# A change to a kernel

A Trainium2 kernel in Tile. Each change is traced through the code before it is run; then its result is given, and at the end why.

## The inputs

From the reference program:

~~~python
D_MODEL = 2048
BATCH = 1
SEQ = 256
DEPTH = 1
DEC_BATCH = 8
DEC_SEQ = 1
PAST_LEN = 1024
PAGE_SIZE = 128
MEM_LEN = 256
CHUNK = 128
G_GROUPS = 8
G_WIDTH = 768
G_GDIM = G_WIDTH // G_GROUPS
SWA_HEADS = 12
SWA_KV = 4
SWA_HD = 64
SWA_WIDTH = SWA_HEADS * SWA_HD
SWA_KV_WIDTH = SWA_KV * SWA_HD
WINDOW = 128
QBLOCK = 128
MEM_HEADS = 4
MEM_HD = 128
MEM_WIDTH = MEM_HEADS * MEM_HD
N_BRANCH = 3
D_FF = 5632
CONV_W = 3
EPS = 1e-6
N_IN = 2 * G_WIDTH + SWA_WIDTH + 2 * SWA_KV_WIDTH + MEM_WIDTH + N_BRANCH * D_MODEL
kernel_name = 'hybrid_gmlp_swa_mem_convffn_step'
_drawn_inputs = setup_inputs
def setup_inputs(seed: int = 0) -> dict:
    key = jax.random.key(seed)
    ks = jax.random.split(key, 32)
    def nrm(k, shape, scale):
        return jax.random.normal(k, shape, jnp.float32) * scale
    win_buf = min(WINDOW, PAST_LEN)
    return {
        'x_prompt': nrm(ks[0], (BATCH, SEQ, D_MODEL), 1.0),
        'x_sample': nrm(ks[1], (DEC_BATCH, DEC_SEQ, D_MODEL), 1.0),
        'cache_swa_k': nrm(ks[2], (DEPTH, DEC_BATCH, win_buf, SWA_KV, SWA_HD), 1.0),
        'cache_swa_v': nrm(ks[3], (DEPTH, DEC_BATCH, win_buf, SWA_KV, SWA_HD), 1.0),
        'cache_mem_k': nrm(ks[4], (DEPTH, DEC_BATCH, MEM_LEN, MEM_HEADS, MEM_HD), 1.0),
        'cache_mem_v': nrm(ks[5], (DEPTH, DEC_BATCH, MEM_LEN, MEM_HEADS, MEM_HD), 1.0),
        'state_conv': nrm(ks[6], (DEPTH, DEC_BATCH, CONV_W - 1, 2 * D_FF), 1.0),
        'mem_prompt': nrm(ks[7], (BATCH, MEM_LEN, D_MODEL), 1.0),
        'norm_mix_g': 1.0 + nrm(ks[8], (DEPTH, D_MODEL), 0.02),
        'w_in': nrm(ks[9], (DEPTH, D_MODEL, N_IN), D_MODEL ** -0.5),
        'gmlp_norm_g': 1.0 + nrm(ks[10], (DEPTH, G_WIDTH), 0.02),
        'gmlp_ws': nrm(ks[11], (DEPTH, G_GROUPS, CHUNK, CHUNK), 0.5 * CHUNK ** -0.5),
        'gmlp_bs': 1.0 + nrm(ks[12], (DEPTH, G_GROUPS, CHUNK), 0.02),
        'attn_sinks': nrm(ks[13], (DEPTH, SWA_HEADS), 0.5),
        'mem_norm_g': 1.0 + nrm(ks[14], (DEPTH, D_MODEL), 0.02),
        'w_mem_kv': nrm(ks[15], (DEPTH, D_MODEL, 2 * MEM_WIDTH), D_MODEL ** -0.5),
        'w_br_g': nrm(ks[16], (DEPTH, G_WIDTH, D_MODEL), G_WIDTH ** -0.5),
        'w_br_a': nrm(ks[17], (DEPTH, SWA_WIDTH, D_MODEL), SWA_WIDTH ** -0.5),
        'w_br_m': nrm(ks[18], (DEPTH, MEM_WIDTH, D_MODEL), MEM_WIDTH ** -0.5),
        'w_out': nrm(ks[19], (DEPTH, D_MODEL, D_MODEL), D_MODEL ** -0.5),
        'norm_ffn_g': 1.0 + nrm(ks[20], (DEPTH, D_MODEL), 0.02),
        'w_up': nrm(ks[21], (DEPTH, D_MODEL, 2 * D_FF), D_MODEL ** -0.5),
        'conv_w': nrm(ks[22], (DEPTH, CONV_W, 2 * D_FF), CONV_W ** -0.5),
        'conv_b': nrm(ks[23], (DEPTH, 2 * D_FF), 0.02),
        'w_down': nrm(ks[24], (DEPTH, D_FF, D_MODEL), D_FF ** -0.5),
        'final_norm_g': 1.0 + nrm(ks[25], (D_MODEL,), 0.02),
    }
def setup_inputs(seed=0):
    import zlib
    import numpy as np
    out = dict(_drawn_inputs(seed))
    spreads = {}
    factors = {'norm_mix_g': 2.766,
     'gmlp_norm_g': 21.27,
     'gmlp_bs': 21.907,
     'attn_sinks': 49.456,
     'mem_norm_g': 21.352,
     'norm_ffn_g': 8.039,
     'conv_b': 10.993,
     'final_norm_g': 20.107,
     'cache_mem_k': 5.028,
     'cache_mem_v': 4.705}
    for name, (base, spread) in spreads.items():
        noise = np.random.default_rng([zlib.crc32(name.encode()), seed]).standard_normal(out[name].shape)
        drawn = base * np.exp(spread * noise) if base else spread * noise
        out[name] = jnp.asarray(drawn.astype(out[name].dtype))
    for name, factor in factors.items():
        out[name] = (out[name] * factor).astype(out[name].dtype)
    return out
~~~

## The kernel

This version passes the check below. Parts that the changes do not touch are left out, as marked.

~~~python
import math
from contextlib import ExitStack
import concourse.bass as bass
import concourse.tile as tile
from concourse import mybir
from concourse.masks import make_identity
from concourse._compat import with_exitstack
F32 = mybir.dt.float32
F32R = mybir.dt.float32r
BF16 = mybir.dt.bfloat16
AF = mybir.ActivationFunctionType
ALU = mybir.AluOpType
AX = mybir.AxisListType
PSUM = bass.MemoryType.PSUM
D = 2048
NP = 256
NS = 8
NT = NP + NS
KB = D // 128
FF = 5632
FB = FF // 128
EPS = 1e-6
# ... lines 23 to 30 left out
class InOrder:
    def __init__(self, tc, eng):
        self.tc, self.eng, self.prev = tc, eng, None
    def __getattr__(self, name):
        f = getattr(self.eng, name)
        def call(*a, **k):
            r = f(*a, **k)
            if self.prev is not None:
# ... lines 39 to 45 left out
def body(ctx, tc, x_prompt, x_sample, cache_swa_k, cache_swa_v, cache_mem_k, cache_mem_v, state_conv,
         mem_prompt, norm_mix_g, w_in, gmlp_norm_g, gmlp_ws, gmlp_bs, attn_sinks, mem_norm_g, w_mem_kv,
         w_br_g, w_br_a, w_br_m, w_out, norm_ffn_g, w_up, conv_w, conv_b, w_down, final_norm_g,
         slope_col,
         y_prompt, y_sample, o_kp, o_vp, o_ks, o_vs, o_mk, o_mv, o_gp, o_gs, o_cp, o_cs):
    nc = tc.nc
    V, S, T, Y, G = (InOrder(tc, e) for e in (nc.vector, nc.scalar, nc.tensor, nc.sync, nc.gpsimd))
    add_, mul_, sub_ = ALU.add, ALU.mult, ALU.subtract
    cst = ctx.enter_context(tc.tile_pool(name="cst", bufs=1))
    res = ctx.enter_context(tc.tile_pool(name="res", bufs=1))
    wp = ctx.enter_context(tc.tile_pool(name="wp", bufs=3))
    sm = ctx.enter_context(tc.tile_pool(name="sm", bufs=4))
    psA = ctx.enter_context(tc.tile_pool(name="psA", bufs=4, space=PSUM))
    psM = ctx.enter_context(tc.tile_pool(name="psM", bufs=4, space=PSUM))
    def acc_t(name="acc"):
        return psA.tile([128, 512], F32, name=name, tag="acc")
    def mis_t(name="mis"):
        return psM.tile([128, 512], F32, name=name, tag="mis")
    TL = {}
    clock = [0]
    def at(slot, fn):
        assert slot > clock[0], (slot, clock[0])
        TL.setdefault(slot, []).append(fn)
    def later(n, fn):
        at(clock[0] + n, fn)
    def pump():
        clock[0] += 1
        for fn in TL.pop(clock[0], ()):
            fn()
    def drain():
        while TL:
            pump()
    def inv_sqrt(dst, v, shape):
        y = sm.tile(shape, F32, name="rs_y", tag="rs_y%d" % shape[1], bufs=2)
        t = sm.tile(shape, F32, name="rs_t", tag="rs_t%d" % shape[1], bufs=2)
        def a():
            S.activation(y, v, AF.Sqrt)
        def b():
            V.reciprocal(y, y)
            V.scalar_tensor_tensor(out=t, in0=y, scalar=-0.5, in1=y, op0=mul_, op1=mul_)
# ... lines 86 to 126 stand in the diff
    xhi = res.tile([128, KB, NT], F32R, name="xhi", tag="xhi")
    xlo = res.tile([128, KB, NT], F32R, name="xlo", tag="xlo")
    gT = cst.tile([128, 64], F32, name="gT")
    cvT = cst.tile([128, 4, 88], F32, name="cvT")
    r_bc = cst.tile([128, NT], F32, name="r_bc")
# ... lines 132 to 192 stand in the diff
    def gains():
        tp = mis_t("gtp")
        T.transpose(out=tp[:, 0:48], in_=grow, identity=ident[:48, :48])
        V.tensor_copy(gT[:, 16:64], tp[:, 0:48])
# ... lines 197 to 203 stand in the diff
        los = [wp.tile([128, 512], F32R, name="wlo", tag="wlo", bufs=6) for _ in range(2)]
        vs = []
        for j in range(2):
            v = (raw[:, j, :n], his[j][:, :n], los[j][:, :n])
            if pairs:
                v = (v[0].rearrange("p (h i d) -> p h i d", h=2, i=3),) + tuple(
                    x.rearrange("p (i h d) -> p h i d", h=2, i=3) for x in v[1:])
            vs.append(v)
        for r, h, l in vs:
# ... lines 213 to 218 stand in the diff
        ws, nxt, pos = {}, 0, 0
        for i, (sp, fn) in enumerate(items):
            if sp is None:
                fn()
                continue
# ... lines 224 to 237 stand in the diff
            fn(ws.pop(i))
# ... lines 239 to 245 stand in the diff
                if pre:
                    pre(kc)
# ... lines 248 to 261 stand in the diff
                        mid(kc)
                    pump()
            return mm
        for kc in range(nkb // 2):
            items.append(((lambda raw, kc=kc: load(raw, kc), 128 * nm, pairs), chunk(kc)))
    def wload(w, c0, n, r0=0):
        def load(raw, kc):
            a = r0 + 256 * kc
            Y.dma_start(raw[:, :, :n], w[a:a + 256, c0:c0 + n].rearrange("(j p) n -> p j n", p=128))
        return load
    def r_evac(name, b0, f=None):
        def evac(m, ps):
            if f is None:
                V.tensor_tensor(R[name][:, b0 + m, :], ps, r_bc, op=mul_)
            else:
                V.scalar_tensor_tensor(out=R[name][:, b0 + m, :], in0=ps, scalar=f, in1=r_bc, op0=mul_, op1=mul_)
        return evac
    win = w_in[0]
    def xab():
        return xhi, xlo
    def f6(name, dt=F32):
        R[name] = R["mix"].tile([128, 6, NT], dt, name=name, tag="f6", bufs=5)
        return R[name]
# ... lines 285 to 294 stand in the diff
        pb = st_pb.enter_context(tc.tile_pool(name="pb", bufs=1))
        R["kvT"] = pb.tile([128, 4, NT], F32, name="kvT")
        R["mkT"] = pb.tile([128, 4, 256], F32, name="mkT")
        R["mv_tm"] = pb.tile([128, 2, 512], F32, name="mv_tm")
        f6("qT")
# ... lines 300 to 316 stand in the diff
    gemm(wload(win, 2304, 512), KB, 4, xab, r_evac("kvT", 0))
    act(lambda: plan())
    def mem_load(i):
        if i < 4:
            ml = M["ml", i] = R["me"].tile([128, 2, 512], F32, name="ml", tag="ml", bufs=2)
            Y.dma_start(ml, mem_prompt[0, :, 512 * i:512 * i + 512].rearrange("(t p) f -> p t f", p=128))
    def mem_prep(kc):
        me = R["me"]
        ml = M["ml", kc // 2][:, :, 256 * (kc % 2):256 * (kc % 2) + 256]
        tp = mis_t("mtp")
        for j in range(2):
            for tb in range(2):
                c = 256 * j + 128 * tb
                T.transpose(out=tp[:, c:c + 128], in_=ml[:, tb, 128 * j:128 * j + 128], identity=ident)
        mhi = me.tile([128, 2, 256], F32R, name="mhi", bufs=2)
        mlo = me.tile([128, 2, 256], F32R, name="mlo", bufs=2)
        g = [gT[:, 16 + 2 * kc + j:17 + 2 * kc + j] for j in range(2)]
        for j in range(2):
            S.activation(mhi[:, j, :], tp[:, 256 * j:256 * j + 256], AF.Copy, scale=g[j])
        for j in range(2):
            V.scalar_tensor_tensor(out=mlo[:, j, :], in0=tp[:, 256 * j:256 * j + 256], scalar=g[j], in1=mhi[:, j, :],
                                   op0=mul_, op1=sub_)
        junk = me.tile([128, 256], BF16, name="junk", bufs=1)
        for tb in range(2):
            S.activation(junk, ml[:, tb, :], AF.Square, accum_out=ssm[:, tb, kc:kc + 1])
        M[kc] = (mhi, mlo)
        if kc % 2:
            later(13, lambda: mem_load(kc // 2 + 2))
    def pre_m(kc):
        if kc == 0:
            f4("qmT")
            R["me"] = st_me.enter_context(tc.tile_pool(name="me", bufs=1, side="right"))
            mem_load(0)
            mem_load(1)
        if kc == 6:
            mem_prep(0)
    gemm(wload(win, 2816, 512), KB, 4, xab, r_evac("qmT", 0, MS), pre=pre_m)
    def mem_norm():
        vm = sm.tile([128, 2], F32, name="vm", bufs=1)
        def a():
            V.reduce_sum(vm, ssm, axis=AX.X)
            V.tensor_scalar(vm, vm, 1.0 / D, EPS, op0=mul_, op1=add_)
            M["n"] = inv_sqrt(rmm, vm, [128, 2])
            M["n"][0]()
        later(3, a)
        later(6, lambda: M["n"][1]())
    def mem_out(c):
        for tb in range(2):
            tr = slice(128 * tb, 128 * tb + 128)
            a = M["acc"][2 * c + tb]
# ... lines 367 to 372 left out
            else:
                S.activation(t, a, AF.Copy, scale=rmm[:, tb:tb + 1])
# ... lines 375 to 379 left out
    def mk_trans(tb):
        tp = mis_t("mktp")
        mk = M["mk", tb]
        for h in range(4):
            T.transpose(out=tp[:, 128 * h:128 * h + 128], in_=mk[:, 128 * h:128 * h + 128], identity=ident)
        later(2, lambda: S.copy(R["mkT"][:, :, 128 * tb:128 * tb + 128], tp.rearrange("p (h t) -> p h t", h=4)))
    def mem_chunk(kc, c):
        def mm(ws):
            if kc == 0 and c == 0:
                M["acc"] = [acc_t("macc") for _ in range(4)]
# ... lines 390 to 394 left out
            for j in range(2):
                hi, lo = ws[j]
                first, last = kc == 0 and j == 0, kc == 7 and j == 1
                for tb in range(2):
                    a = slice(128 * tb, 128 * tb + 128)
                    o = M["acc"][2 * c + tb]
                    T.matmul(o, lhsT=mhi[:, j, a], rhs=hi, start=first, stop=False)
                    T.matmul(o, lhsT=mhi[:, j, a], rhs=lo, start=False, stop=False)
                    T.matmul(o, lhsT=mlo[:, j, a], rhs=hi, start=False, stop=last)
# ... lines 404 to 407 left out
    for kc in range(8):
        for c in range(2):
            items.append(((lambda raw, kc=kc, c=c: wload(w_mem_kv[0], 512 * c, 512)(raw, kc), 512, False),
# ... lines 411 to 415 left out
    for c in range(2):
        gemm(wload(win, 384 * c, 384), KB, 3, xab, r_evac("uT", 3 * c))
    for c in range(2):
        gemm(wload(win, 768 + 384 * c, 384), KB, 3, xab, r_evac("vT", 3 * c))
# ... lines 420 to 432 left out
    def mem_closed():
        st_me.close()
        f4("om_hi", F32R)
        f4("om_lo", F32R)
    def conv_plan(p, b):
        sv = state_conv[0].rearrange("b r (n q i) -> q (b r) n i", q=4, i=32)
        st = {}
        def opening():
            s5 = st["p"] = st_s5.enter_context(tc.tile_pool(name="s5", bufs=1))
            st["crow"] = []
            for c in range(4):
                crow = s5.tile([88, 128], F32, name="crow", bufs=4)
                Y.dma_start(crow, (conv_w[0, c] if c < 3 else conv_b[0]).rearrange("(k p) -> k p", p=128))
                st["crow"].append(crow)
            for c in range(2):
                load(c)
        def load(c):
# ... lines 450 to 453 left out
        def taps_(i):
            tp = mis_t("ctp")
            T.transpose(out=tp[:, 0:88], in_=st["crow"][i], identity=ident[:88, :88])
            later(1, lambda: V.tensor_copy(cvT[:, i, :], tp[:, 0:88]))
        def rows(c, k):
            ns = slice(22 * c + 11 * k, 22 * c + 11 * k + 11)
# ... lines 460 to 464 left out
            def w(i):
                return cvT[:, i, ns].unsqueeze(2).to_broadcast([128, 11, 8])
            def one():
                G.tensor_tensor(P8[:, ns, :], sr[:, :, :, 0], w(0), op=mul_)
                G.tensor_tensor(t1, sr[:, :, :, 1], w(1), op=mul_)
                G.tensor_tensor(P8[:, ns, :], P8[:, ns, :], t1, op=add_)
                if k and c < 2:
                    load(c + 2)
# ... lines 473 to 476 left out
        for c in range(4):
            for k in range(2):
                p(b + 20 + 5 * k + (10 * c if c < 2 else 10 * c + 6), rows, c, k)
        p(b + 65, st_s5.close)
    def swa_plan(p, b):
        st, A, B = {}, {}, {}
        def opening():
            s2 = st["c"] = st_s2.enter_context(tc.tile_pool(name="s2", bufs=1))
            sp = st["p"] = st_s2p.enter_context(tc.tile_pool(name="s2p", bufs=1))
# ... lines 486 to 499 left out
            Y.dma_start(st["sinkb"], attn_sinks[0].partition_broadcast(128))
            Y.dma_start(st["slc"], slope_col)
            for bb in range(4):
                Y.dma_start(st["sinkc"][32 * bb:32 * bb + 12, :], attn_sinks[0].rearrange("(h o) -> h o", o=1))
        def kv_tokens():
            kvT = R["kvT"]
            tp, tp2 = mis_t("vtp"), mis_t("ktp")
            for tb in range(2):
                for q in range(2):
                    c = 128 * (2 * tb + q)
                    T.transpose(out=tp[:, c:c + 128], in_=kvT[:, 2 + q, 128 * tb:128 * tb + 128], identity=ident)
            for q in range(2):
                T.transpose(out=tp2[:, 128 * q:128 * q + 128], in_=kvT[:, q, 128:256], identity=ident)
            def cp():
                S.copy(st["vv_tm"], tp.rearrange("p (a b) -> p a b", a=2))
                S.copy(st["k_tm"], tp2[:, 0:256])
            later(1, cp)
        def kv_tokens_s():
            tp = mis_t("kstp")
            for c in range(4):
                T.transpose(out=tp[:8, 128 * c:128 * c + 128], in_=R["kvT"][:, c, 256:264], identity=ident)
# ... lines 521 to 539 left out
        def biased(t):
# ... lines 541 to 545 left out
            nm = A["nm", t] = sm.tile([128, 2], F32, name="nm")
# ... lines 547 to 549 left out
        def expd(t):
            q, half, i = heads[t]
            h = 6 * q + 3 * half + i
            s, nm = A["s", t], A.pop(("nm", t))
# ... lines 554 to 615 left out
        def load(n, src, b):
# ... lines 617 to 634 left out
        def s_bias(k):
            sS = B["sS", k] = st["s"].tile([128, 129], F32, name="sS", tag="sS", bufs=2)
            V.scalar_tensor_tensor(out=sS, in0=st["Ds"], scalar=st["slc"], in1=B["ps"][:, 0:129], op0=mul_, op1=add_)
            nm = B["nm", k] = sm.tile([128, 1], F32, name="nm1")
            V.reduce_max(nm, sS, axis=AX.X)
            V.tensor_scalar(nm, nm, st["sinkc"], -1.0, op0=ALU.max, op1=mul_)
        def s_exp(k):
            sS, nm = B["sS", k], B["nm", k]
# ... lines 643 to 680 left out
        def s_out(lo):
            for q in range(2):
                for half in range(2):
                    pr = slice(64 * half, 64 * half + 64)
                    o = st["nv"][pr, q].rearrange("p b i -> p i b")[:, 3 * half:3 * half + 3, :]
                    hi = R["oa_hi"][pr, 3 * q:3 * q + 3, 256:264]
# ... lines 687 to 713 left out
    def mem_plan(p):
        A, st = {}, {}
# ... lines 716 to 745 left out
        def s_max():
            nm = A["nm"] = sm.tile([32, 1], F32, name="nm3", bufs=1)
# ... lines 748 to 756 left out
        def s_back():
            tp = A["st2"] = mis_t("stt2")
            for jb in range(2):
                T.transpose(out=tp[:, 32 * jb:32 * jb + 32], in_=A["pS"][:, 128 * jb:128 * jb + 128],
                            identity=ident[:32, :32])
# ... lines 762 to 810 left out
        def maxed(h):
            nm = A["nm", h] = sm.tile([128, 2], F32, name="nm2", bufs=2)
            V.reduce_max(nm, A["ps", h].rearrange("p (a b) -> p a b", a=2), axis=AX.X)
            V.tensor_scalar(nm, nm, -1.0, None, op0=mul_)
        def expd(h):
            p_ = A["p", h] = st["v"].tile([128, 2, 256], F32, name="p_", tag="p_", bufs=2)
            den = A["d", h] = sm.tile([128, 2], F32, name="den2", bufs=2)
            ps, nm = A.pop(("ps", h)), A["nm", h]
# ... lines 819 to 872 left out
    def gmlp_plan(p, b):
        st, A = {}, {}
# ... lines 875 to 885 left out
        def loads():
            for c in range(2):
                Y.dma_start(st["wr", c], gmlp_ws[0, 4 * c:4 * c + 4].rearrange("g t s -> t g s"))
            Y.dma_start(st["bsr"], gmlp_bs[0])
            Y.dma_start(st["gbc"], gmlp_norm_g[0].partition_broadcast(128))
            Y.dma_start(st["w00"], gmlp_ws[0, :, 0, 0].partition_broadcast(8))
            Y.dma_start(st["b00"], gmlp_bs[0, :, 0].partition_broadcast(8))
# ... lines 893 to 897 left out
        def w_trans(c):
            tp = A["w", c] = mis_t("wtp")
            for g in range(4):
                T.transpose(out=tp[:, 128 * g:128 * g + 128], in_=st["wr", c][:, g, :], identity=ident)
        def w_copy(c):
            S.copy(st["wT"][:, 4 * c:4 * c + 4, :], A.pop(("w", c)).rearrange("p (g t) -> p g t", g=4))
        def b_trans():
            tp = A["b"] = mis_t("bstp")
            T.transpose(out=tp[:, 0:8], in_=st["bsr"], identity=ident[:8, :8])
        def b_copy():
            V.tensor_copy(st["bsT"], A.pop("b")[:, 0:8])
        def rows(tb):
            return (128, st["vg"][:, tb, :]) if tb < 2 else (8, st["vs"])
        def v_trans(tb, i):
            n, _ = rows(tb)
            tp = A["v", tb, i] = mis_t("vgtp")
            for k in range(4 - 2 * i):
                T.transpose(out=tp[:n, 128 * k:128 * k + 128], in_=R["vT"][:, 4 * i + k, 128 * tb:128 * tb + n],
                            identity=ident)
        def v_copy(tb, i):
            n, d = rows(tb)
            c = 512 - 256 * i
            V.tensor_copy(d[:, 512 * i:512 * i + c], A.pop(("v", tb, i))[:n, 0:c])
        def v_sq(tb):
            n, d = rows(tb)
            j = st["p"].tile([128, 768], BF16, name="gj")
            S.activation(j[:n], d, AF.Square, accum_out=st["ss"][:n, tb:tb + 1])
        def v_var():
            V.tensor_scalar(st["ss"], st["ss"], 1.0 / 768, EPS, op0=mul_, op1=add_)
            A["n"] = inv_sqrt(st["rv"], st["ss"], [128, 3])
            A["n"][0]()
        def v_norm(tb):
            n, d = rows(tb)
            V.scalar_tensor_tensor(out=d, in0=d, scalar=st["rv"][:n, tb:tb + 1], in1=st["gbc"][:n], op0=mul_, op1=mul_)
        def v_store():
            G.dma_start(o_gp[0, 0], st["vg"][:, 1, :])
            G.dma_start(o_gs[0, :, 0, :], st["vs"])
        def mix(gp):
            ps = A["m", gp] = mis_t("mps")
# ... lines 937 to 940 left out
        def mix_out(gp):
            ps = A.pop(("m", gp))
            for g in range(2):
                gg = 2 * gp + g
                V.tensor_scalar(st["vg"][:, :, 96 * gg:96 * gg + 96],
                                ps[:, 192 * g:192 * g + 192].rearrange("p (t c) -> p t c", t=2),
                                st["bsT"][:, gg:gg + 1], None, op0=add_)
        def m_trans(bp):
            tp = A["t", bp] = mis_t("mtp_")
            for k in range(2):
                for tb in range(2):
                    f = 128 * (2 * bp + k)
                    T.transpose(out=tp[:, 256 * k + 128 * tb:256 * k + 128 * tb + 128], in_=st["vg"][:, tb, f:f + 128],
                                identity=ident)
        def m_mul(bp):
            u = R["uT"][:, 2 * bp:2 * bp + 2, 0:256]
            V.tensor_tensor(u, A.pop(("t", bp)).rearrange("p (b t) -> p b t", b=2), u, op=mul_)
        def s_mix():
            v = st["vs"].rearrange("p (g c) -> p g c", g=8)
            V.tensor_tensor(v, v, st["w00"].unsqueeze(2).to_broadcast([8, 8, 96]), op=mul_)
            V.tensor_tensor(v, v, st["b00"].unsqueeze(2).to_broadcast([8, 8, 96]), op=add_)
        def s_trans():
            tp = A["s"] = mis_t("astp")
            for k in range(6):
                T.transpose(out=tp[:, 8 * k:8 * k + 8], in_=st["vs"][:, 128 * k:128 * k + 128], identity=ident[:8, :8])
        def s_mul():
            V.tensor_tensor(R["uT"][:, :, 256:264], A.pop("s")[:, 0:48].rearrange("p (b t) -> p b t", b=6),
# ... lines 968 to 970 left out
        def o_hi(i):
            k = slice(2 * i, 2 * i + 2)
            S.copy(R["og_hi"][:, k, :], R["uT"][:, k, :])
        def o_lo(i):
            k = slice(2 * i, 2 * i + 2)
            V.tensor_tensor(R["og_lo"][:, k, :], R["uT"][:, k, :], R["og_hi"][:, k, :], op=sub_)
# ... lines 977 to 986 left out
        for tb in range(3):
# ... lines 988 to 993 left out
        for tb in range(3):
# ... lines 995 to 1008 left out
        p(b + 61, st_s1.close)
    def gates(gi):
        for br in range(3):
            def pre(kc, br=br):
                if kc == 0:
                    R["gt", gi, br] = R["gtp%d" % (gi % 2)].tile([128, 4, NT], F32, name="gt", tag="gt")
            def evac(m, ps, br=br):
                gt = R["gt", gi, br]
                V.tensor_tensor(gt[:, m, :], ps, r_bc, op=mul_)
                if m % 2:
                    later(2, lambda: S.activation(gt[:, m - 1:m + 1, :], gt[:, m - 1:m + 1, :], AF.Sigmoid))
            gemm(wload(win, 3328 + D * br + 512 * gi, 512), KB, 4, xab, evac, pre=pre)
    def wload_a(c0):
        def load(raw, kc):
            for j in range(2):
                q, i = (2 * kc + j) // 3, (2 * kc + j) % 3
                for half in range(2):
                    a = 64 * (6 * q + 3 * half + i)
                    Y.dma_start(raw[64 * half:64 * half + 64, j, :], w_br_a[0, a:a + 64, c0:c0 + 512])
        return load
    def open_gt():
        R["gtp1"] = st_gt.enter_context(tc.tile_pool(name="gtp1", bufs=3, side="right"))
    def open_merge():
        drain()
        st_pb.close()
        mg = st_mg.enter_context(tc.tile_pool(name="mg", bufs=1))
        R["m"] = (mg.tile([128, KB, NT], F32R, name="mghi"), mg.tile([128, KB, NT], F32R, name="mglo"))
# ... lines 1036 to 1039 left out
    def branch(gi):
        c0 = 512 * gi
        for br, (ld_, nk, nm) in enumerate(((wload(w_br_g[0], c0, 512), 6, "og"), (wload_a(c0), 6, "oa"),
                                            (wload(w_br_m[0], c0, 512), 4, "om"))):
            def evac(m, ps, br=br):
                g0, gt = R["gt", gi, 0], R["gt", gi, br]
                V.tensor_tensor(gt[:, m, :], ps, gt[:, m, :], op=mul_)
                if br:
                    later(2, lambda: V.tensor_tensor(g0[:, m, :], g0[:, m, :], gt[:, m, :], op=add_))
                if br == 2:
                    hi, lo = (x[:, 4 * gi + m, :] for x in R["m"])
                    later(3, lambda: S.copy(hi, g0[:, m, :]))
                    later(5, lambda: V.tensor_tensor(lo, g0[:, m, :], hi, op=sub_))
            gemm(ld_, nk, 4, lambda nm=nm: (R[nm + "_hi"], R[nm + "_lo"]), evac)
    branch(0)
    gates(2)
    branch(1)
    gates(3)
    branch(2)
    branch(3)
    def square(kb):
        if kb == 0:
            S.activation(ssum, xT[:, kb, :], AF.Square)
            return ssum
        sq = sm.tile([128, NT], F32, name="sq", tag="sq", bufs=4)
        S.activation(sq, xT[:, kb, :], AF.Square)
        return sq
    def open_xg():
        R["xg"] = (res.tile([128, KB, NT], F32R, name="xg_hi", tag="xhi"),
                   res.tile([128, KB, NT], F32R, name="xg_lo", tag="xlo"))
    act(open_xg)
    def out_evac(gi):
        def evac(m, ps):
            kb = 4 * gi + m
            x = xT[:, kb, :]
            hi, lo = (t[:, kb, :] for t in R["xg"])
            g = gT[:, 32 + kb:33 + kb]
            V.tensor_tensor(x, ps, x, op=add_)
            def one():
                S.activation(hi, x, AF.Copy, scale=g)
                sq = square(kb)
                if kb:
                    later(2, lambda: G.tensor_tensor(ssum, ssum, sq, op=add_))
                later(2, lambda: V.scalar_tensor_tensor(out=lo, in0=x, scalar=g, in1=hi, op0=mul_, op1=sub_))
            later(1, one)
        return evac
# ... lines 1086 to 1095 stand in the diff
        st_mix.close()
        ff = R["ff"] = ctx.enter_context(tc.tile_pool(name="ff", bufs=1))
        R["a"] = (ff.tile([128, 24, NT], F32R, name="ahi"), ff.tile([128, 24, NT], F32R, name="alo"))
        R["C"] = [ff.tile([128, 4, 32], F32, name="C%d" % i) for i in range(2)]
        R["CT"] = ff.tile([128, 88, 32], F32, name="CT")
        for c in R["C"]:
            G.memset(c, 0.0)
    act(open_ff)
    def taps(n0, ab, st, a0):
        H, t = st["H", ab], st[ab]
        def bias(m):
            n = n0 + m
            S.activation(t[:, m, :], H[:, m, 2:], AF.Identity, scale=cvT[:, 2, n:n + 1], bias=cvT[:, 3, n:n + 1])
        def tap(m, i):
            n = n0 + m
            V.scalar_tensor_tensor(out=t[:, m, 0:256], in0=H[:, m, i:256 + i], scalar=cvT[:, i, n:n + 1],
                                   in1=t[:, m, 0:256], op0=mul_, op1=add_)
        def rows():
            V.tensor_tensor(t[:, :, 256:264], t[:, :, 256:264], P8[:, n0:n0 + 4, :], op=add_)
            G.tensor_copy(R["C"][ab][:, :, 0:10], H[:, :, 256:266])
        def turn():
            V.transpose(R["CT"][:, n0:n0 + 4, :].rearrange("p n i -> p (n i)"),
                        R["C"][ab].rearrange("p n i -> p (n i)"))
        for m in range(4):
            later(1 + 4 * m, lambda m=m: bias(m))
            later(3 + 4 * m, lambda m=m: tap(m, 1))
            later(5 + 4 * m, lambda m=m: tap(m, 0))
        later(18, rows)
        later(21, turn)
        if ab == 0:
            later(20, lambda: S.activation(t, t, AF.Gelu_apprx_tanh))
            return
        ahi, alo = R["a"]
        for c in range(2):
            o, a = slice(2 * c, 2 * c + 2), slice(a0 + 2 * c, a0 + 2 * c + 2)
            later(20 + 2 * c, lambda o=o: V.tensor_tensor(t[:, o, :], st[0][:, o, :], t[:, o, :], op=mul_))
            later(22 + 2 * c, lambda o=o, a=a: S.copy(ahi[:, a, :], t[:, o, :]))
            later(24 + 2 * c, lambda o=o, a=a: V.tensor_tensor(alo[:, a, :], t[:, o, :], ahi[:, a, :], op=sub_))
    def conv_group(gq, half):
        f0 = 4 * gq if half == 0 else 24 + 4 * gq
        st = {}
        for ab in range(2):
            n0 = f0 + FB * ab
            def pre(kc, ab=ab):
                if kc == 0:
                    st["H", ab] = R["ff"].tile([128, 4, NT + 2], F32, name="H", bufs=2)
                    G.memset(st["H", ab][:, :, 0:2], 0.0)
                    st[ab] = R["ff"].tile([128, 4, NT], F32, name="t", bufs=3)
            def evac(m, ps, n0=n0, ab=ab):
                V.tensor_tensor(st["H", ab][:, m, 2:], ps, r2_bc, op=mul_)
                if m == 3:
                    taps(n0, ab, st, 4 * gq)
            gemm(wload(w_up[0], 128 * n0, 512), KB, 4, lambda: R["xg"], evac, pre=pre)
# ... lines 1149 to 1155 left out
    def down(gi, half, nk):
        def pre(kc):
            if kc == 0 and half == 1 and gi == 0:
                R["y"] = (res.tile([128, 2, D], F32, name="y_tm", tag="xhi"),
                          res.tile([8, D], F32, name="ys_tm", tag="xlo"))
# ... lines 1161 to 1164 left out
            if kc == 2 and half == 1 and gi == 3:
                S.activation(warm, ones[:, 0:1], AF.Sqrt)
            if kc == 0 and half == 1:
                R["yg"] = R["ff"].tile([128, 4, NT], F32, name="yg", bufs=2)
        def evac(m, ps):
            kb = 4 * gi + m
            x = xT[:, kb, :]
            V.tensor_tensor(x, ps, x, op=add_)
            if half == 0:
                return
            yg, g = R["yg"], gT[:, 48 + kb:49 + kb]
            def one():
                sq = square(kb)
                if gi == 3 and m > 1:
                    last_sq.append(sq)
                elif kb:
                    later(2, lambda: G.tensor_tensor(ssum, ssum, sq, op=add_))
                V.tensor_scalar(yg[:, m, :], x, g, None, op0=mul_)
                if gi == 3 and m == 0:
                    R["yt"] = [mis_t("ytp") for _ in range(3)]
# ... lines 1185 to 1193 left out
        gemm(wload(w_down[0], 512 * gi, 512, r0=3072 * half), nk, 4, lambda: R["a"], evac, pre=pre)
    def y_trans(gi, yg, tb):
        np_ = 128 if tb < 2 else 8
        tp = mis_t("ytp")
        for m in range(4):
            T.transpose(out=tp[:np_, 128 * m:128 * m + 128], in_=yg[:, m, 128 * tb:128 * tb + np_], identity=ident)
        c = slice(512 * gi, 512 * gi + 512)
        dst = R["y"][0][:, tb, c] if tb < 2 else R["y"][1][:, c]
        def copy():
            if tb == 1:
                V.tensor_copy(dst, tp[:np_, :])
            else:
                S.copy(dst, tp[:np_, :])
        later(2, copy)
    def y_block(m):
        for tb in range(3):
            np_ = 128 if tb < 2 else 8
            T.transpose(out=R["yt"][tb][:np_, 128 * m:128 * m + 128], in_=R["yg"][:, m, 128 * tb:128 * tb + np_],
                        identity=ident)
# ... lines 1213 to 1221 left out
    nts = [acc_t("nt") for _ in range(3)]
    def sums(q, start, stop):
        for tb in range(3):
            np_ = 128 if tb < 2 else 8
            T.matmul(nts[tb][:np_, 0:1], lhsT=q[:, 128 * tb:128 * tb + np_], rhs=ones[:, 0:1], start=start, stop=stop)
    sums(ssum, True, False)
# ... lines 1228 to 1231 left out
    nv = sm.tile([128, 3], F32, name="nv_", tag="nv_", bufs=2)
    ry = sm.tile([128, 3], F32, name="ry", bufs=1)
    G.memset(nv, 1.0)
    for tb in range(3):
        np_ = 128 if tb < 2 else 8
        V.tensor_scalar(nv[:np_, tb:tb + 1], nts[tb][:np_, 0:1], 1.0 / D, EPS, op0=mul_, op1=add_)
    for f in inv_sqrt(ry, nv, [128, 3]):
        f()
    def scaled_v(dst, src, r):
        V.tensor_scalar(dst, src, r, None, op0=mul_)
    def scaled_s(dst, src, r):
        S.activation(dst, src, AF.Copy, scale=r)
    for k, tb, f in ((0, 0, scaled_v), (0, 1, scaled_s), (1, 0, scaled_v), (1, 1, scaled_v), (2, 0, scaled_s),
                     (2, 1, scaled_v), (3, 0, scaled_s), (3, 1, scaled_v)):
        c = slice(512 * k, 512 * k + 512)
        if (k, tb) == (3, 1):
            scaled_v(ys_tm[:, 0:1536], ys_tm[:, 0:1536], ry[:8, 2:3])
            scaled_v(ys_tm[:, 1536:2048], R["yt"][2][:8, :], ry[:8, 2:3])
            Y.dma_start(y_sample[:, 0, :], ys_tm)
        f(y_tm[:, tb, c], R["yt"][tb] if k == 3 else y_tm[:, tb, c], ry[:, tb:tb + 1])
        Y.dma_start(y_prompt[0, 128 * tb:128 * tb + 128, c], y_tm[:, tb, c])
_INS = ['x_prompt', 'x_sample', 'cache_swa_k', 'cache_swa_v', 'cache_mem_k', 'cache_mem_v', 'state_conv',
        'mem_prompt', 'norm_mix_g', 'w_in', 'gmlp_norm_g', 'gmlp_ws', 'gmlp_bs', 'attn_sinks', 'mem_norm_g',
# ... lines 1255 to 1259 left out
def kernel(**inputs):
# ... lines 1261 to 1265 left out
    def add(name, a):
        arrays[f"in_{name}_dram"] = a
        args.append(nc.dram_tensor(f"in_{name}_dram", a.shape, mybir.dt.from_np(a.dtype), kind="ExternalInput").ap())
# ... lines 1269 to 1275 left out
    for i, shape in enumerate(_OUTS):
        args.append(nc.dram_tensor(f"out_{i}_dram", shape, F32, kind="ExternalOutput").ap())
# ... lines 1278 to 1281 left out
~~~

## The check

Each version is built for the chip and then run in the instruction-level simulator with its race detector on. The run must end, and the outputs must be finite and agree with the reference within bounds. A version can fail by a data race, a semaphore race, a deadlock, NaN or inf, wrong values, a read of memory that it has not written, or a refusal by the build. The simulator fills memory that was never written with NaN and refuses most reads of bytes that still belong to an earlier tile. Tile gives a tile its slot at its first write; tiles of one tag take their slots in the order in which the code first writes them, while other ready work may be reordered; a deadlock over slots is found when the kernel is built.

## Change 1, to the kernel above

~~~diff
--- before.py
+++ after.py
@@ -86,41 +86,37 @@
             V.tensor_tensor(t, t, v, op=mul_)
             V.scalar_tensor_tensor(out=dst, in0=t, scalar=1.5, in1=y, op0=add_, op1=mul_)
         return a, b
-    def token_norm(srcs, out):
+    def token_norm(src, dst):
         st = {}
         def a():
             tp = st["tp"] = mis_t("ntp")
-            for tb in range(3):
-                np_ = 128 if tb < 2 else 8
-                for i, q in enumerate(srcs):
-                    T.matmul(tp[:np_, tb:tb + 1], lhsT=q[:, 128 * tb:128 * tb + np_], rhs=ones[:, 0:1],
-                             start=i == 0, stop=i == len(srcs) - 1)
-            v = st["v"] = sm.tile([128, 3], F32, name="nv_", tag="nv_", bufs=2)
-            G.memset(v, 1.0)
+            T.matmul(tp[:, :NT], lhsT=ones, rhs=src, start=True, stop=True)
         def b():
-            tp, v = st["tp"], st["v"]
-            V.tensor_scalar(v[:, 0:2], tp[:, 0:2], 1.0 / D, EPS, op0=mul_, op1=add_)
-            V.tensor_scalar(v[:8, 2:3], tp[:8, 2:3], 1.0 / D, EPS, op0=mul_, op1=add_)
-            st["f"] = inv_sqrt(out, v, [128, 3])
-            st["f"][0]()
-        return a, b, lambda: st["f"][1]()
-    def spread(r, dst):
-        st = {}
-        def a():
-            dg = st["dg"] = sm.tile([128, NT], F32, name="dg", tag="sq", bufs=4)
-            V.tensor_scalar(dg[:, 0:128], ident, r[:, 0:1], None, op0=mul_)
-            V.tensor_scalar(dg[:, 128:256], ident, r[:, 1:2], None, op0=mul_)
-            V.tensor_scalar(dg[:8, 256:264], ident[:8, :8], r[:8, 2:3], None, op0=mul_)
-        def b():
-            tp, dg = mis_t("stp"), st["dg"]
-            T.matmul(tp[:, 0:256], lhsT=ones, rhs=dg[:, 0:256], start=True, stop=True)
-            T.matmul(tp[:, 256:264], lhsT=ones[:8, :], rhs=dg[:8, 256:264], start=True, stop=True)
-            V.tensor_copy(dst, tp[:, :NT])
-        return a, b
+            v = st["v"] = sm.tile([128, NT], F32, name="nvb", tag="sq", bufs=4)
+            V.tensor_scalar(v, st["tp"][:, :NT], 1.0 / D, EPS, op0=mul_, op1=add_)
+            S.activation(dst, v, AF.Sqrt)
+        def c():
+            y = st["y"] = sm.tile([128, NT], F32, name="nyb", tag="sq", bufs=4)
+            V.reciprocal(y, dst)
+        def d():
+            v, y = st["v"], st["y"]
+            V.scalar_tensor_tensor(out=dst, in0=y, scalar=-0.5, in1=y, op0=mul_, op1=mul_)
+            V.tensor_tensor(v, dst, v, op=mul_)
+            V.scalar_tensor_tensor(out=dst, in0=v, scalar=1.5, in1=y, op0=add_, op1=mul_)
+        return a, b, c, d
+    st_ld = ExitStack()
+    ld = st_ld.enter_context(tc.tile_pool(name="ld", bufs=1, side="right"))
+    xls = [ld.tile([128, 2, 256], F32, name="xl%d" % i) for i in range(8)]
+    xs = ld.tile([128, 128], F32, name="xs")
+    gm = ld.tile([128, 128], F32, name="gm")
+    grow = ld.tile([48, 128], F32, name="grow")
+    ones = cst.tile([128, 128], F32, name="ones")
+    G.memset(ones, 1.0)
+    G.memset(gm, 0.0)
+    S.dma_start(xs, x_sample.rearrange("b o (k f) -> (b o k) f", f=128))
+    S.dma_start(gm[0:16, :], norm_mix_g[0].rearrange("(k p) -> k p", p=128))
     ident = cst.tile([128, 128], F32, name="ident")
     make_identity(nc, ident)
-    ones = cst.tile([128, 128], F32, name="ones")
-    G.memset(ones, 1.0)
     warm = cst.tile([128, 1], F32, name="warm")
     S.activation(warm, ones[:, 0:1], AF.Sqrt)
     xT = res.tile([128, KB, NT], F32, name="xT")
@@ -132,61 +128,76 @@
     r2_bc = cst.tile([128, NT], F32, name="r2_bc")
     P8 = cst.tile([128, 88, 8], F32, name="P8")
     ssum = cst.tile([128, NT], F32, name="ssum")
-    rx = cst.tile([128, 3], F32, name="rx")
     ST = cst.tile([128, 2, 32], F32, name="ST")
     pTs = cst.tile([128, 2, 32], F32, name="pTs")
     ssm = cst.tile([128, 2, 8], F32, name="ssm")
     rmm = cst.tile([128, 2], F32, name="rmm")
     R, M, held = {}, {}, {}
-    st_ld, st_mix, st_pb, st_me, st_gt, st_s2, st_s2p, st_s3k, st_s3v, st_s1, st_s5, st_mg = (
-        ExitStack() for _ in range(12))
-    ld = st_ld.enter_context(tc.tile_pool(name="ld", bufs=1))
-    xls = [ld.tile([128, 2, 256], F32, name="xl%d" % i) for i in range(8)]
-    xs = ld.tile([8, D], F32, name="xs")
-    gm = ld.tile([16, 128], F32, name="gm")
-    grow = ld.tile([48, 128], F32, name="grow")
+    st_mix, st_pb, st_me, st_gt, st_s2, st_s2p, st_s3k, st_s3v, st_s1, st_s5, st_mg = (
+        ExitStack() for _ in range(11))
+    NP_ = slice(0, NP)
+    NS_ = slice(NP, NT)
     def x_load(i):
         Y.dma_start(xls[i], x_prompt[0, :, 256 * i:256 * i + 256].rearrange("(t p) f -> p t f", p=128))
-        if i == 0:
-            Y.dma_start(gm, norm_mix_g[0].rearrange("(k p) -> k p", p=128))
-            Y.dma_start(xs, x_sample[:, 0, :])
         if i == 7:
             for j, g in enumerate((mem_norm_g[0], norm_ffn_g[0], final_norm_g)):
                 Y.dma_start(grow[16 * j:16 * j + 16, :], g.rearrange("(k p) -> k p", p=128))
+    def x_first():
+        tx = mis_t("xstp")
+        T.transpose(out=tx[:, 0:128], in_=xs, identity=ident)
+        T.transpose(out=tx[:, 128:256], in_=gm, identity=ident)
+        tp = mis_t("xtp")
+        tps = [tp[:, 256 * j:256 * j + 256] for j in range(2)]
+        for j in range(2):
+            for t in range(2):
+                T.transpose(out=tps[j][:, 128 * t:128 * t + 128], in_=xls[0][:, t, 128 * j:128 * j + 128], identity=ident)
+        rows = tx[:, 0:128].rearrange("p (b k) -> p k b", k=KB)
+        gx = sm.tile([128, KB, NS], F32, name="gx", bufs=1)
+        V.tensor_copy(gT[:, 0:16], tx[:, 128:144])
+        V.tensor_tensor(gx, rows, gT[:, 0:16].unsqueeze(2).to_broadcast([128, KB, NS]), op=mul_)
+        S.activation(xhi[:, 0, NP_], tps[0], AF.Copy, scale=gT[:, 0:1])
+        S.copy(xhi[:, :, NS_], gx)
+        V.tensor_scalar(xhi[:, 1, NP_], tps[1], gT[:, 1:2], None, op0=mul_)
+        V.scalar_tensor_tensor(out=xlo[:, 0, NP_], in0=tps[0], scalar=gT[:, 0:1], in1=xhi[:, 0, NP_],
+                               op0=mul_, op1=sub_)
+        V.tensor_tensor(xlo[:, :, NS_], gx, xhi[:, :, NS_], op=sub_)
+        def second():
+            V.scalar_tensor_tensor(out=xlo[:, 1, NP_], in0=tps[1], scalar=gT[:, 1:2], in1=xhi[:, 1, NP_],
+                                   op0=mul_, op1=sub_)
+        def kept():
+            x_kept(0, tps)
+            V.tensor_copy(xT[:, :, NS_], rows)
+            G.tensor_tensor(gx, xT[:, :, NS_], xT[:, :, NS_], op=mul_)
+            later(4, lambda: V.reduce_sum(ssum[:, NS_], gx.rearrange("p k b -> p b k"), axis=AX.X))
+        return second, kept
     def x_parts(k0):
-        if k0 == 0:
-            tp = mis_t("gtp")
-            T.transpose(out=tp[:, 0:16], in_=gm, identity=ident[:16, :16])
-            V.tensor_copy(gT[:, 0:16], tp[:, 0:16])
         xl = xls[k0 // 2]
-        tps = []
+        tp = mis_t("xtp")
+        tps = [tp[:, 256 * j:256 * j + 256] for j in range(2)]
         for j in range(2):
-            kb = k0 + j
-            tp = mis_t("xtp")
             js = slice(128 * j, 128 * j + 128)
-            T.transpose(out=tp[:, 0:128], in_=xl[:, 0, js], identity=ident)
-            T.transpose(out=tp[:, 128:256], in_=xl[:, 1, js], identity=ident)
-            T.transpose(out=tp[:, 256:264], in_=xs[:, 128 * kb:128 * kb + 128], identity=ident[:8, :8])
-            tps.append(tp[:, :NT])
+            for t in range(2):
+                T.transpose(out=tps[j][:, 128 * t:128 * t + 128], in_=xl[:, t, js], identity=ident)
         for j in range(2):
-            S.activation(xhi[:, k0 + j, :], tps[j], AF.Copy, scale=gT[:, k0 + j:k0 + j + 1])
+            S.activation(xhi[:, k0 + j, NP_], tps[j], AF.Copy, scale=gT[:, k0 + j:k0 + j + 1])
         for j in range(2):
-            V.scalar_tensor_tensor(out=xlo[:, k0 + j, :], in0=tps[j], scalar=gT[:, k0 + j:k0 + j + 1],
-                                   in1=xhi[:, k0 + j, :], op0=mul_, op1=sub_)
+            V.scalar_tensor_tensor(out=xlo[:, k0 + j, NP_], in0=tps[j], scalar=gT[:, k0 + j:k0 + j + 1],
+                                   in1=xhi[:, k0 + j, NP_], op0=mul_, op1=sub_)
         return tps
     def x_kept(k0, tps):
-        S.copy(xT[:, k0, :], tps[0])
-        V.tensor_copy(xT[:, k0 + 1, :], tps[1])
-        sq = [sm.tile([128, NT], F32, name="sq", tag="sq", bufs=4) if k0 + j else ssum for j in range(2)]
+        S.copy(xT[:, k0, NP_], tps[0])
+        V.tensor_copy(xT[:, k0 + 1, NP_], tps[1])
+        sq = [sm.tile([128, NT], F32, name="sq", tag="sq", bufs=4)[:, NP_] if k0 + j else ssum[:, NP_]
+              for j in range(2)]
         S.activation(sq[0], tps[0], AF.Square)
         if k0 < KB - 2:
-            G.tensor_tensor(sq[1], xT[:, k0 + 1, :], xT[:, k0 + 1, :], op=mul_)
+            G.tensor_tensor(sq[1], xT[:, k0 + 1, NP_], xT[:, k0 + 1, NP_], op=mul_)
         else:
             S.activation(sq[1], tps[1], AF.Square)
         E = G if k0 < KB - 2 else V
         if k0:
-            E.tensor_tensor(ssum, ssum, sq[0], op=add_)
-        E.tensor_tensor(ssum, ssum, sq[1], op=add_)
+            E.tensor_tensor(ssum[:, NP_], ssum[:, NP_], sq[0], op=add_)
+        E.tensor_tensor(ssum[:, NP_], ssum[:, NP_], sq[1], op=add_)
     def x_pair(k0):
         if k0 < KB:
             x_kept(k0, x_parts(k0))
@@ -197,7 +208,7 @@
     items = []
     def act(fn):
         items.append((None, fn))
-    def split(load, n, pairs):
+    def split(load, n, pairs, between=None):
         raw = wp.tile([128, 2, 512], F32, name="raw", tag="raw", bufs=4)
         load(raw)
         his = [wp.tile([128, 512], F32R, name="whi", tag="whi", bufs=6) for _ in range(2)]
@@ -213,6 +224,8 @@
             S.copy(h, r)
         for r, h, l in vs:
             V.tensor_tensor(l, r, h, op=sub_)
+            if between and r is vs[0][0]:
+                between()
         return list(zip(his, los))
     def run():
         chunks = [i for i, it in enumerate(items) if it[0]]
@@ -224,14 +237,16 @@
             look = pos + (0 if pos == 0 else 1 if pos < 4 else 2)
             while nxt < len(chunks) and nxt <= look:
                 if nxt == 0:
-                    wake = mis_t("wake")
+                    x_load(0)
+                    wake = acc_t("wake")
+                    for _ in range(6):
+                        T.matmul(wake[:, 0:128], lhsT=ones, rhs=ones, start=True, stop=True)
+                    second, held["x"] = x_first()
                     for _ in range(5):
                         T.matmul(wake[:, 0:128], lhsT=ones, rhs=ones, start=True, stop=True)
-                    x_load(0)
-                    held["x"] = x_parts(0)
-                    for _ in range(3):
-                        T.matmul(wake[:, 0:128], lhsT=ones, rhs=ones, start=True, stop=True)
-                ws[chunks[nxt]] = split(*items[chunks[nxt]][0])
+                    ws[chunks[0]] = split(*items[chunks[0]][0], between=second)
+                else:
+                    ws[chunks[nxt]] = split(*items[chunks[nxt]][0])
                 nxt += 1
                 if nxt < 8:
                     x_load(nxt)
@@ -239,7 +254,7 @@
             pos += 1
     def blk(t, m):
         return t[:, 128 * m:128 * m + 128]
-    def gemm(load, nkb, nm, ab, evac, pairs=False, pre=None, mid=None, banks=None):
+    def gemm(load, nkb, nm, ab, evac, pairs=False, pre=None, mid=None, banks=None, lead=False):
         st = {}
         def chunk(kc):
             def mm(ws):
@@ -248,14 +263,20 @@
                 if kc == 0:
                     st["acc"] = banks() if banks else [acc_t() for _ in range(nm)]
                 ahi, alo = ab()
+                def three(m, j):
+                    o, kb = st["acc"][m][:, :NT], 2 * kc + j
+                    hi, lo = blk(ws[j][0], m), blk(ws[j][1], m)
+                    T.matmul(o, lhsT=hi, rhs=ahi[:, kb, :], start=kb == 0, stop=False)
+                    T.matmul(o, lhsT=hi, rhs=alo[:, kb, :], start=False, stop=False)
+                    T.matmul(o, lhsT=lo, rhs=ahi[:, kb, :], start=False, stop=kb == nkb - 1)
+                early = lead and kc == 0
+                if early:
+                    for m in range(nm):
+                        three(m, 0)
                 for m in range(nm):
                     o = st["acc"][m][:, :NT]
-                    for j in range(2):
-                        kb = 2 * kc + j
-                        hi, lo = blk(ws[j][0], m), blk(ws[j][1], m)
-                        T.matmul(o, lhsT=hi, rhs=ahi[:, kb, :], start=kb == 0, stop=False)
-                        T.matmul(o, lhsT=hi, rhs=alo[:, kb, :], start=False, stop=False)
-                        T.matmul(o, lhsT=lo, rhs=ahi[:, kb, :], start=False, stop=kb == nkb - 1)
+                    for j in range(early, 2):
+                        three(m, j)
                     if kc == nkb // 2 - 1:
                         evac(m, o)
                     if mid and m == 0:
@@ -285,10 +306,13 @@
     def f4(name, dt=F32):
         R[name] = R["mix"].tile([128, 4, NT], dt, name=name, tag="f4", bufs=3)
         return R[name]
-    def pre_q0(kc):
+    def mid_q0(kc):
         if kc == 0:
-            x_kept(0, held.pop("x"))
-            x_pair(2)
+            tps = x_parts(2)
+            held.pop("x")()
+            x_kept(2, tps)
+        else:
+            x_pair(2 * kc + 2)
     def open_mix():
         st_ld.close()
         R["mix"] = st_mix.enter_context(tc.tile_pool(name="mix", bufs=1))
@@ -300,17 +324,11 @@
         for m in range(3):
             r_evac("qT", 0, QS)(m, held[m])
     def x_norm():
-        a, b, c = token_norm([ssum], rx)
-        d, e = spread(rx, r_bc)
-        later(1, a)
-        later(2, b)
-        later(5, c)
-        later(5, d)
-        later(8, e)
+        for f, n in zip(token_norm(ssum, r_bc), (1, 2, 4, 6)):
+            later(n, f)
         later(9, gains)
         later(10, open_mix)
-    gemm(wload(win, 1536, 384), KB, 3, xab, held.__setitem__, pairs=True, pre=pre_q0,
-         mid=lambda kc: kc and x_pair(2 * kc + 2))
+    gemm(wload(win, 1536, 384), KB, 3, xab, held.__setitem__, pairs=True, mid=mid_q0, lead=True)
     act(x_norm)
     gemm(wload(win, 1536 + 384, 384), KB, 3, xab, r_evac("qT", 3, QS), pairs=True,
          banks=lambda: [acc_t(), mis_t("acc_"), mis_t("acc_")])
@@ -1086,10 +1104,8 @@
     for gi in range(4):
         gemm(wload(w_out[0], 512 * gi, 512), KB, 4, lambda: R["m"], out_evac(gi))
     def open_ff():
-        a, b, c = token_norm([ssum], rx)
-        d, e = spread(rx, r2_bc)
         later(3, lambda: S.activation(warm, ones[:, 0:1], AF.Sqrt))
-        for f, n in ((a, 7), (b, 9), (c, 12), (d, 13), (e, 16)):
+        for f, n in zip(token_norm(ssum, r2_bc), (7, 9, 12, 14)):
             later(n, f)
         st_mg.close()
         st_gt.close()
~~~

### Trace

1. Hunks in order.
- `token_norm` becomes a ones-matmul of `src` into a "mis" bank, then three stages on [128, NT] tiles of tag "sq". `spread` goes.
- `ld` opens early with `side="right"`. `xs` is [128,128], `gm` is [128,128], and both are filled by `S.dma_start`.
- `rx` goes, and the stack list has 11 names.
- `x_first` is new. `x_parts` and `x_kept` work on `NP_`, with both blocks in one bank.
- `split` gains `between`.
- `run` puts `wake` in "acc".
- `gemm` gains `lead`.
- `mid_q0` replaces `pre_q0`.
- `x_norm` and `open_ff` have new schedules.

2. Is the norm arithmetic right? `T.matmul(tp[:, :NT], lhsT=ones, rhs=src...)` gives every output partition the sum of 128 partitions of `ssum`. That is 264 fp32 columns, within one bank. Stage b makes v = sum/D + EPS and dst = sqrt(v). Stage c makes y = 1/dst. Stage d makes dst = -0.5·y·y, then v = dst·v, then dst = (v+1.5)·y, which is one Newton step. `dst` is overwritten only after `V.reciprocal(y, dst)` has read it, as the two come in that code order and Tile tracks the dependency. The old partial v with its memset is not needed, because all 264 columns are written.

3. When is the result read? For x, the stages run at +1, +2, +4 and +6. `open_mix` at +10 is the first to use `r_bc`. For the FFN they run at +7 to +14, and the first `evac` with `r2_bc` comes in chunk 7, after 28 pumps. The last `out_evac` work lies at +1 and +3, before +7, so `ssum` is complete in code order. Both reads come late enough.

4. Tag "sq" has 4 slots. v and y live together from +4 to +6. In both places no new `square` is issued then, and the earlier sq tiles end at the GpSimd or Vector adds. No later tile blocks an earlier reader.

5. Sample rows. `"b o (k f) -> (b o k) f"` gives row 16b+k, column f. After the transpose, tx[f, 16b+k] = x[b, 128k+f]. `rearrange("p (b k) -> p k b", k=KB)` gives rows[p,k,b] = x[b,128k+p], which is what xT[p,k,256+b] needs. `gm` is zeroed in all 128 rows, then rows 0 to 15 are loaded. tx[:,128:144] is therefore gT[:,0:16] and no unwritten row enters the transpose. The memset and the DMA overlap on `gm`, so they get a tracked dependency in that order.

6. Are xhi and xlo complete before the matmuls? Block 0 NP: the S activation, then V subtracts. Block 1 NP: `V.tensor_scalar(xhi[:, 1, NP_], ...)`, with xlo by `second`. NS for all 16 blocks: `S.copy(xhi[:, :, NS_], gx)` and `V.tensor_tensor(xlo[:, :, NS_], gx, ...)`. Does `second` run at all? `r is vs[0][0]` compares the same tuple element in the first pass of the loop, so it is true once, and `split` finishes before `fn(ws.pop(i))`. Blocks 0 and 1 are therefore complete.

7. Later blocks. kc=0 mid calls `x_parts(2)`, using xls[1]. At pos 0, look 0, nxt becomes 1 and `x_load(1)` has been issued. kc=1 needs xls[2]: pos 1, look 2 loads 2 and 3. kc=4 needs xls[5], loaded at pos 3. kc=6 calls `x_pair(14)` with xls[7], loaded at pos 4 when nxt reaches 7. kc=7 gives k0=16 and does nothing. Each pair is produced at m==0 of the chunk before its use.

8. `lead`. For kc=0, three(m,0) runs for m=0..2 with `start=kb == 0` true in three separate banks. Then `range(True, 2)` gives j=1 with start false. A bool is a valid range bound, and False gives both j elsewhere. Stop stays at kb==nkb-1. No group's first matmul clears another group, since each m has its own bank.

9. Sum of squares. `kept` runs `x_kept(0, tps)` at kc=0 before `x_kept(2, tps)`: S writes ssum[:,NP_], then G adds. For NS, `gx` becomes xT² on G, and `reduce_sum` at clock 4 views it as "p b k" and reduces k into [128,8]. The G rewrite of `gx` comes after its readers (the S copy and the V subtraction) in code order and is tracked. Both column ranges of `ssum` exist well before clock 25. No sum column is left out: x_kept touches only NP_.

10. PSUM slots. "acc": wake, then three accumulators, makes four. Gemm 2's `acc_t()` is the fifth and can take wake's bank, whose last matmul is long past. "mis": tx and the first xtp live until `kept`, and x_parts(2) takes a third. x_pair(4) takes the fourth, and x_pair(6) needs the first after `kept` has released it. During gemm 2 there are two acc_, ntp and gtp, so four. No wait points at something later.

11. Bank sharing. tps[0] and tps[1] now lie in one bank, read by S and V. A ScalarE read beside a VectorE read of one bank and quadrant does collide, as the Trainium skill's PSUM page says. Both are views of one Tile tile, though, and Tile serializes any same-bank pair of two engines within a tensor. The added edges run in code order, as do `InOrder`'s, so no cycle arises. The transposes on TensorE write disjoint columns, nothing accumulates there, and they run in queue order.

12. Operands. `V.tensor_tensor(gx, rows, gT...)` has one PSUM input. GpSimd touches `gx`, `xT`, `sq` and `ssum`, all in SBUF. V writing F32R is already seen in the `lo` writes. `x_kept` squares of PSUM are on S. Each is legal.

13. Pool order. `ld` is on the right and is closed by `open_mix`. `me` opens on the right later, in `pre_m`. `gains` at +9 reads `grow` before the close at +10. The printed right-hand stack stays nested.

14. Space. `gx` adds 512 bytes to sm, and `rx` goes (32 padded). The merge phase looks fullest: cst 9312, res 50688, wp 40960, printed sm about 5024+512, f6 and f4 31680+12672, six gt 25344, mg 33792. The sum is 209984, against about 212,800. About 2,850 bytes remain for tiles in left-out lines, where about 3,330 remained before. Unseen tiles between about those two figures would break it, and that cannot be settled from the page. The FFN phase sums to about 199 thousand bytes. At loading time `ld` is smaller than before, since `xs` fell from 8192 to 512 bytes.

15. Weighing. No printed line yields a fault. The residual risks are the narrow space total in the merge phase and left-out users of `rx`; the printed ones are all replaced. The riskiest new access is the shared bank of tps[0] and tps[1] read by S and V, closed by `tps = [tp[:, 256 * j:256 * j + 256] for j in range(2)]`, which keeps both in one tracked tile. The forecast is that the version will pass.

Verdict before the run: it passes the check (chance of passing: 87 in 100).

### Result

The version passed the check. It also gave the right result on a Trainium2 chip.

## Why change 1 passed

A near version deadlocked:

~~~text
DeadlockException: Deadlock detected!
Tile xtp_173 (needed by I-174, InstMatmult from kernel.py::37) is waiting for a slot of tag 'mis' of pool 'psM' (bufs=4); all of that tag's slots are held by xstp_121, xtp_124, xtp_125, xtp_170.
Tile raw_355 (needed by I-356, InstDMACopy from kernel.py::37) is waiting for a slot of tag 'raw' (without tag= or offset=, a tile's tag is its name) of pool 'wp' (bufs=4); all of that tag's slots are held by raw_202, raw_213, raw_261, raw_308.
If the tiles on a line above must be live at the same time, raise bufs= for their tag or give some of them another tag.
  line 1291, in kernel: with tile.TileContext(nc) as tc:
~~~

From that version to this one (the hunks that bear on the fault; one other is left out):

~~~diff
--- before.py
+++ after.py
@@ -144,8 +144,9 @@
                 Y.dma_start(grow[16 * j:16 * j + 16, :], g.rearrange("(k p) -> k p", p=128))
     def x_first():
-        tg, tx = mis_t("gtp"), mis_t("xstp")
+        tx = mis_t("xstp")
         T.transpose(out=tx[:, 0:128], in_=xs, identity=ident)
-        T.transpose(out=tg[:, 0:128], in_=gm, identity=ident)
-        tps = [mis_t("xtp")[:, NP_] for _ in range(2)]
+        T.transpose(out=tx[:, 128:256], in_=gm, identity=ident)
+        tp = mis_t("xtp")
+        tps = [tp[:, 256 * j:256 * j + 256] for j in range(2)]
         for j in range(2):
             for t in range(2):
@@ -172,11 +173,10 @@
     def x_parts(k0):
         xl = xls[k0 // 2]
-        tps = []
+        tp = mis_t("xtp")
+        tps = [tp[:, 256 * j:256 * j + 256] for j in range(2)]
         for j in range(2):
-            tp = mis_t("xtp")
             js = slice(128 * j, 128 * j + 128)
             for t in range(2):
-                T.transpose(out=tp[:, 128 * t:128 * t + 128], in_=xl[:, t, js], identity=ident)
-            tps.append(tp[:, NP_])
+                T.transpose(out=tps[j][:, 128 * t:128 * t + 128], in_=xl[:, t, js], identity=ident)
         for j in range(2):
             S.activation(xhi[:, k0 + j, NP_], tps[j], AF.Copy, scale=gT[:, k0 + j:k0 + j + 1])
@@ -239,5 +239,5 @@
                 if nxt == 0:
                     x_load(0)
-                    wake = mis_t("wake")
+                    wake = acc_t("wake")
                     for _ in range(6):
                         T.matmul(wake[:, 0:128], lhsT=ones, rhs=ones, start=True, stop=True)
@@ -308,7 +308,10 @@
         return R[name]
     def mid_q0(kc):
-        x_pair(2 * kc + 2)
         if kc == 0:
+            tps = x_parts(2)
             held.pop("x")()
+            x_kept(2, tps)
+        else:
+            x_pair(2 * kc + 2)
     def open_mix():
         st_ld.close()
~~~

The place to count is the four 'mis' slots at the start of the first gemm. `x_first` holds `tx` and one `xtp`, both still read later by `kept`. `mid_q0` then calls `x_parts(2)`, which takes one more `xtp`. That makes three live tiles, and `held.pop("x")()` follows before any further one is requested.

The near version gave each block its own bank and called `x_pair(2 * kc + 2)` before `held.pop("x")()`. Its `xstp_121`, `xtp_124` and `xtp_125` were waiting for `kept`, and `xtp_170` took the fourth slot. `xtp_173` needed a fifth. The readers that would free the first three stood later in code order, behind `x_parts(2)` work on the same engines through `InOrder`, and that work needed `xtp_173`. The message names exactly these four holders. The blocked `raw_355` is likely a consequence, since weight chunks queue behind the same stalled engines.

The deciding rule comes from the code and the message: tiles that must be live together may not exceed `bufs=4`, and a releasing reader may not stand behind the request it has to satisfy. Packing two blocks per bank lowers the demand: by count it leaves three live tiles at the request of `x_parts(2)`. Running `kept` before `x_kept(2, tps)` releases two tiles sooner, but it still comes after all requests of `x_parts(2)`, so with one bank per block the fifth request would remain. Neither change was run alone. Moving `wake` to "acc" also frees pressure, but `wake` is not among the holders.

The trace in hindsight. The forecast was right. Step 10 decided it: it counts `tx`, the first `xtp` and the third tile of `x_parts(2)`, and lets `kept` release before reuse. Step 15 ranks the shared bank as the riskiest access, whereas the near version shows that slot demand was the closer danger.

Recounted: step 14 sums to 209984, leaving about 2,850 of about 212,800. The pass settles its open doubt about unseen tiles, and likewise left-out users of `rx`. Step 14 rested on left-out lines, as its own text says. The chip run supports step 11 only for this program; the page's collision rule stands.

To carry over. When a change moves deferred readers of PSUM tiles past new tile requests of the same tag, count the tiles live at each request against `bufs`, and, where `InOrder` or a dependency fixes the order, check that the reader that frees a slot is written before the request that needs it.
